# A change to a kernel

A Trainium2 kernel in Tile. Each change is traced through the code before it is run; then its result is given, and at the end why.

## The inputs

From the reference program:

~~~python
D_MODEL = 1024
BATCH = 1
SEQ = 512
DEPTH = 1
DEC_BATCH = 8
DEC_SEQ = 8
PAST_LEN = 1024
PAGE_SIZE = 128
H_RET = 8
DK_RET = 64
DV_RET = 64
D_RET = H_RET * DV_RET
RET_CHUNK = 128
H_ATT = 8
HD_ATT = 64
D_ATT = H_ATT * HD_ATT
BRANCHES = ((128, 1), (512, 4), (2048, 16))
MAX_WINDOW = 2048
Q_BLOCK = 128
D_MIX = D_RET + D_ATT
D_IN = 2 * H_RET * DK_RET + 2 * D_RET + 3 * D_ATT
D_FF = 2816
CONV_W = 3
EPS = 1e-6
kernel_name = 'hybrid_retention_dilated_attn_convffn_step'
_drawn_inputs = setup_inputs
def setup_inputs(seed: int = 0) -> dict:
    key = jax.random.key(seed)
    ks = jax.random.split(key, 20)
    win_rows = min(MAX_WINDOW, PAST_LEN)
    nrm = jax.random.normal
    f32 = jnp.float32
    return {
        'x_prompt': nrm(ks[0], (BATCH, SEQ, D_MODEL), f32),
        'x_sample': nrm(ks[1], (DEC_BATCH, DEC_SEQ, D_MODEL), f32),
        'state_ret': 0.5 * nrm(ks[2], (DEC_BATCH, H_RET, DK_RET, DV_RET), f32),
        'cache_win_k': nrm(ks[3], (DEC_BATCH, win_rows, H_ATT, HD_ATT), f32),
        'cache_win_v': nrm(ks[4], (DEC_BATCH, win_rows, H_ATT, HD_ATT), f32),
        'state_conv': nrm(ks[5], (DEC_BATCH, CONV_W - 1, D_FF), f32),
        'norm1_w': 1.0 + 0.02 * nrm(ks[6], (D_MODEL,), f32),
        'w_in': nrm(ks[7], (D_MODEL, D_IN), f32) * D_MODEL ** -0.5,
        'ret_gn_w': 1.0 + 0.02 * nrm(ks[8], (D_RET,), f32),
        'ret_gn_b': 0.02 * nrm(ks[9], (D_RET,), f32),
        'w_out': nrm(ks[10], (D_MIX, D_MODEL), f32) * D_MIX ** -0.5,
        'norm2_w': 1.0 + 0.02 * nrm(ks[11], (D_MODEL,), f32),
        'w_up': nrm(ks[12], (D_MODEL, 2 * D_FF), f32) * D_MODEL ** -0.5,
        'conv_w': nrm(ks[13], (CONV_W, D_FF), f32) * CONV_W ** -0.5,
        'conv_b': 0.02 * nrm(ks[14], (D_FF,), f32),
        'w_down': nrm(ks[15], (D_FF, D_MODEL), f32) * D_FF ** -0.5,
        'normf_w': 1.0 + 0.02 * nrm(ks[16], (D_MODEL,), f32),
    }
def setup_inputs(seed=0):
    import zlib
    import numpy as np
    out = dict(_drawn_inputs(seed))
    spreads = {}
    factors = {'ret_gn_w': 6.819, 'ret_gn_b': 6.786, 'norm2_w': 2.755, 'conv_b': 5.992, 'normf_w': 2.864}
    for name, (base, spread) in spreads.items():
        noise = np.random.default_rng([zlib.crc32(name.encode()), seed]).standard_normal(out[name].shape)
        drawn = base * np.exp(spread * noise) if base else spread * noise
        out[name] = __import__('jax').numpy.asarray(drawn.astype(out[name].dtype))
    for name, factor in factors.items():
        out[name] = (out[name] * factor).astype(out[name].dtype)
    return out
~~~

## The kernel

This version passes the check below. Parts that the changes do not touch are left out, as marked.

~~~python
import math
from contextlib import ExitStack
import numpy as np
import concourse.bass as bass
import concourse.tile as tile
from concourse import mybir
from concourse._compat import with_exitstack
F32 = mybir.dt.float32
F32R = mybir.dt.float32r
I32 = mybir.dt.int32
AF = mybir.ActivationFunctionType
OP = mybir.AluOpType
AX = mybir.AxisListType
PSUM = bass.MemoryType.PSUM
P = 128
D = 1024
NP = 512
NS = 64
T = NP + NS
H2 = T // 2
B = 8
TS = 8
PAST = 1024
H = 8
DH = 64
DFF = 2816
NF = DFF // P
KD = D // P
KEYS = 768
SK = KEYS + TS
EPS = 1e-6
C0 = 224
def _constants():
# ... lines 34 to 36 left out
    pos = np.concatenate([np.arange(NP), np.tile(np.arange(TS), B)])
# ... lines 38 to 54 left out
    ident = np.eye(P)
# ... lines 56 to 69 left out
    def bias(h, d):
        c = ((d >= 0) & (d <= 128)).astype(int) + ((d >= 0) & (d <= 512) & (d % 4 == 0)) \
            + ((d >= 0) & (d <= 2048) & (d % 16 == 0))
        return np.where(c > 0, slopes[h] * d - np.log(np.maximum(c, 1)), 1e30)
# ... lines 74 to 84 left out
class Merge:
    def __init__(self):
        self.clock, self.live, self.n = 0.0, [], 0
    def floor(self):
        return min([e["vt"] for e in self.live if e["left"] and not e["stuck"]], default=0.0)
    def add(self, gen, left=None, delay=0.0):
        self.n += 1
        self.live.append({"g": gen, "left": left, "vt": self.floor(), "at": self.clock + delay, "n": self.n,
                          "stuck": False})
    def run(self, until=None):
        while self.live and not (until and until()):
            free = [e for e in self.live if not e["stuck"]]
            assert free, "every stream waits"
            ok = [e for e in free if e["at"] <= self.clock]
            if ok:
                e = min(ok, key=lambda e: (e["left"] is not None, e["vt"] if e["left"] else e["at"], e["n"]))
            else:
                e = min(free, key=lambda e: (e["at"], e["n"]))
                self.clock = e["at"]
            try:
                c = next(e["g"])
            except StopIteration:
                self.live.remove(e)
                c = (0.0, 0.0)
            if c is None:
                e["stuck"] = True
                continue
            low = self.floor()
            for x in self.live:
                if x["stuck"]:
                    x["stuck"] = False
                    x["vt"] = max(x["vt"], low)
            self.clock += c[0]
            e["at"] = self.clock + c[1]
            if e["left"]:
                p = c[2] if len(c) > 2 else c[0]
                e["vt"] += p / e["left"]
                e["left"] = max(e["left"] - p, 2000.0)
@with_exitstack
def decoder_step(ctx, tc, a):
    nc = tc.nc
    pe, dve, act, pool, sp = nc.tensor, nc.vector, nc.scalar, nc.gpsimd, nc.sync
    ctx.enter_context(tc.manual_schedule())
    cst = ctx.enter_context(tc.tile_pool(name="cst", bufs=1))
    wp = ctx.enter_context(tc.tile_pool(name="wp", bufs=3))
    big = ctx.enter_context(tc.tile_pool(name="big", bufs=2))
    psd = ctx.enter_context(tc.tile_pool(name="psd", bufs=2, space=PSUM))
    psm = []
    def mtile():
        return psm[0].tile([P, 512], F32, name="m", tag="m")
    def dtile():
        return psd.tile([P, 1024], F32, name="d", tag="d")
    def f32(ap):
        return ap.bitcast(F32)
    def wsrc(w, m, k0, k1):
        return w.rearrange("(k p) c -> p k c", p=P)[:, k0:k1, m * P:(m + 1) * P]
    chunks = []
    IN_ORDER = [4 * sec + hp for hp in range(4) for sec in (1, 2, 0)]
    IN_ORDER += [4 * sec + hp for hp in range(4) for sec in (5, 4, 6)]
    IN_ORDER += [12 + hp for hp in range(4)]
    for m in IN_ORDER:
        chunks.append((("in", m, 0), a["w_in"], m, 0, 8))
    for m in range(8):
        chunks.append((("out", m, 0), a["w_out"], m, 0, 8))
    NFH = 11
# ... lines 150 to 159 left out
    def w_load(upto):
        while state["load"] < min(upto, len(chunks)):
            w_load_part(state["load"], 0, 8)
            state["load"] += 1
    def w_load_part(i, c0, c1):
        _, w, m, k0, k1 = chunks[i]
        if i not in raw:
            raw[i] = wp.tile([P, 8, P], F32, name="wraw", tag="wraw", bufs=3)
        c1 = min(c1, k1 - k0)
        sp.dma_start(raw[i][:, c0:c1], wsrc(w, m, k0 + c0, k0 + c1))
    def w_split_hi(i, c0=0, c1=None):
        if i >= len(chunks) or i in split and c0 == 0:
            return
        if i not in split:
            split[i] = [wp.tile([P, 8, P], F32R, name="whi", tag="whi", bufs=2), None]
        c = slice(c0, c1 or chunks[i][4] - chunks[i][3])
        act.activation(split[i][0][:, c], raw[i][:, c], AF.Copy)
    def w_split_lo(i, c0=0, c1=None):
        if i >= len(chunks) or split[i][1] is not None and c0 == 0:
            return
        if split[i][1] is None:
            split[i][1] = wp.tile([P, 8, P], F32R, name="wlo", tag="wlo", bufs=2)
        hi, lo = split[i]
        n = chunks[i][4] - chunks[i][3]
        c = slice(c0, c1 or n)
        dve.tensor_sub(lo[:, c], raw[i][:, c], f32(hi[:, c]))
        if c.stop == n:
            raw.pop(i)
    def w_split(n):
        for i in range(state["use"], n):
            w_split_hi(i)
            w_split_lo(i)
    def w_next(key):
        i = state["use"]
        assert chunks[i][0] == key, (chunks[i][0], key)
        w_split(i + 1)
        state["use"] += 1
        return i, split.pop(i)
    def dense(ps, key, xhi, xlo, k0, k1, first, last, rows=None):
        i, (hi, lo) = w_next(key)
        w_split_hi(i + 1)
        for k in range(k0, k1):
            for wt, x in ((hi, xhi), (hi, xlo), (lo, xhi)):
                for s in range(2):
                    pe.matmul(ps[:, C0 + s * H2:C0 + (s + 1) * H2], wt[:, rows[k] if rows else k - k0], x[k][:, s * H2:(s + 1) * H2],
                              start=first and k == k0 and wt is hi and x is xhi,
                              stop=last and k == k1 - 1 and wt is lo)
            if k == k0 + 1:
                w_split_lo(i + 1)
            if k == k0 + 3:
                w_load(i + 4)
            yield 738.0, 0.0
    def tok(ps):
        return ps[:, C0:C0 + T]
    ident = cst.tile([P, P], F32, name="ident")
    small = cst.tile([P, 128 + 64 + 8 + 16 + 40 + 40 + 8 + 128], F32, name="small")
# ... lines 216 to 218 left out
    def take(n):
        nonlocal o
        o += n
        return small[:, o - n:o]
# ... lines 223 to 230 left out
    vec = cst.tile([P, 112], F32, name="vec")
# ... lines 232 to 234 left out
    xT = cst.tile([P, KD, T], F32, name="xT")
    rstd_b = cst.tile([P, T], F32, name="rstd_b")
    stat = cst.tile([P, 40], F32, name="stat")
    def rows_of(j):
        return (P, slice(j * P, (j + 1) * P)) if j < 4 else (NS, slice(NP, T))
    def rsqrt_steps(dst, v, t):
        dve.tensor_scalar(dst.bitcast(I32), v.bitcast(I32), -0.5, 1597463007.0, op0=OP.mult, op1=OP.add)
        for _ in range(3):
            yield 0.0, 700.0
            dve.tensor_mul(t, dst, dst)
            dve.scalar_tensor_tensor(t, t, -0.5, v, op0=OP.mult, op1=OP.mult)
            dve.scalar_tensor_tensor(dst, t, 1.5, dst, op0=OP.add, op1=OP.mult)
    def rsqrt(dst, v, t):
        for _ in rsqrt_steps(dst, v, t):
            pass
    def rstd_cols(dst, ss, n):
        dve.tensor_scalar(ss, ss, 1.0 / n, EPS, op0=OP.mult, op1=OP.add)
        rsqrt(dst, ss, stat[:, 35:40])
    def row_broadcast(dst, cols):
        p1, p2 = mtile(), mtile()
        for j in range(5):
            r, s = rows_of(j)
            ps = p1[:, s] if j < 4 else p2[:, :NS]
            pe.transpose(ps, cols[:r, j:j + 1].to_broadcast([r, P]), ident[:r, :r])
        dve.tensor_copy(dst[:, :NP], p1)
        dve.tensor_copy(dst[:, NP:], p2[:, :NS])
    def halves():
        return [(h2, slice(h2 * 64, h2 * 64 + 64)) for h2 in range(2)]
    mg = Merge()
    xhi = big.tile([P, KD, T], F32R, name="bhi", tag="bhi", bufs=1)
    xlo = big.tile([P, KD, T], F32R, name="blo", tag="blo", bufs=1)
    xhis, xlos = [xhi[:, k] for k in range(KD)], [xlo[:, k] for k in range(KD)]
    ldx = ctx.enter_context(ExitStack())
    ld = ldx.enter_context(tc.tile_pool(name="ld", bufs=1, reuse_waits="tile"))
    psx = ldx.enter_context(tc.tile_pool(name="psx", bufs=2, space=PSUM, reuse_waits="tile"))
    xn = ld.tile([P, 5, D], F32, name="xn")
    vrows = ld.tile([P, P], F32, name="vrows")
    act.dma_start(ident, a["c_ident"])
    act.dma_start(vrows[:KD], a["norm1_w"].rearrange("(f p) -> f p", p=P))
    xq = a["x_prompt"].rearrange("a (j p) c -> p (a j) c", p=P)
    for q in range(4):
# ... lines 276 to 292 left out
    junk = ld.tile([P, 512], F32, name="junk")
    junk2 = ld.tile([P, 512], F32, name="junk2")
    def squares(j, h, eng):
        r, _ = rows_of(j)
        x = xn[:r, j, h * 512:(h + 1) * 512]
        out = (ss, ss_b)[h][:r, j:j + 1]
        if eng is act:
            act.activation(junk[:r], x, AF.Square, accum_out=out)
        else:
            dve.scalar_tensor_tensor(junk2[:r], x, 1.0, x, op0=OP.mult, op1=OP.mult, accum_out=out)
    kds, kready, scaled = {}, set(), []
    def load_kdec(hp):
        kds[hp] = cst.tile([P, T], F32, name="kdec", tag="kdec", bufs=1)
        sp.dma_start(kds[hp], a["c_kdec"][:, hp])
        yield 0.0, 3000.0
        while not scaled:
            yield None
        pool.tensor_tensor(kds[hp], kds[hp], rstd_b, op=OP.mult)
        kready.add(hp)
    split_k, wk, free = [], set(), []
    def xt_tile():
        return psx.tile([P, 1024], F32, name="px", tag="px")
    def x_split(k, ps):
        act.activation(xhi[:, k], ps[:, :T], AF.Copy, scale=n1[:, k:k + 1])
        yield 0.0, 750.0
        dve.scalar_tensor_tensor(xlo[:, k], ps[:, :T], n1[:, k:k + 1], f32(xhi[:, k]), op0=OP.mult, op1=OP.subtract)
        (dve.tensor_copy if k % 2 else act.copy)(xT[:, k], ps[:, :T])
        yield 0.0, 700.0
        split_k.append(k)
        for e in (2 * k, 2 * k + 1)[:2 if k > 2 else 0]:
            j, h = (e - 6) % 5, (e - 6) // 5
            squares(j, h, (act, dve)[e % 2])
        yield 0.0, 700.0
        free.append(k)
    def x_tiles():
        pt = xt_tile()
        pe.transpose(pt[:, :KD], vrows[:KD], ident[:KD, :KD])
        dve.tensor_copy(n1, pt[:, :KD])
        for k in range(KD):
            while k - len(free) > 1:
                yield None
            ps = xt_tile()
            for j in range(5):
                r, s = rows_of(j)
                pe.transpose(ps[:, s], xn[:r, j, k * P:(k + 1) * P], ident[:r, :r])
            mg.add(x_split(k, ps), None, 760.0)
            yield 560.0, 0.0 if k % 2 == 0 else 1000.0
        while len(free) < KD:
            yield None
        dve.tensor_add(ss, ss, ss_b)
        dve.tensor_scalar(ss, ss, 1.0 / D, EPS, op0=OP.mult, op1=OP.add)
        yield from rsqrt_steps(rstd, ss, stat[:, 35:40])
        yield 0.0, 300.0
        ps = xt_tile()
        for j in range(5):
            r, s = rows_of(j)
            pe.transpose(ps[:, s], rstd[:r, j:j + 1].to_broadcast([r, P]), ident[:r, :r])
        act.copy(rstd_b, ps[:, :T])
        scaled.append(1)
        yield 400.0, 0.0
        ps = xt_tile()
        pe.transpose(ps[:, :112], vrows[:112], ident[:112, :112])
        dve.tensor_copy(vec[:, KD:], ps[:, KD:112])
        yield 150.0, 0.0
    def w_first():
        for i, h in ((0, 0), (1, 0), (0, 1), (1, 1)):
            w_split_hi(i, 4 * h, 4 * h + 4)
            yield 0.0, 600.0
            w_split_lo(i, 4 * h, 4 * h + 4)
            wk.add((i, h))
            yield 0.0, 1500.0
    first = {}
    def in_first():
        ps = [dtile() for _ in range(2)]
        for m, p in zip(IN_ORDER, ps):
            first[m] = p
        steps = sorted(((k + 2 * i, -i, i, k) for i in range(2) for k in range(KD)))
        for _, _, i, k in steps:
            while k not in split_k or (i, k // 4) not in wk:
                yield None
            hi, lo = split[i]
            for wt, x in ((hi, xhis), (hi, xlos), (lo, xhis)):
                for s in range(2):
                    pe.matmul(ps[i][:, C0 + s * H2:C0 + (s + 1) * H2], wt[:, k], x[k][:, s * H2:(s + 1) * H2],
                              start=k == 0 and wt is hi and x is xhis, stop=k == KD - 1 and wt is lo)
            if k == KD - 1:
                state["use"] += 1
                split.pop(i)
                if i == 0:
                    w_split_hi(2)
                    w_split_lo(2)
            if i == 1 and k > 4:
                w_load(k - 1)
            yield 738.0, 0.0
    mg.add(x_tiles())
    mg.add(w_first(), None, 300.0)
    mg.add(load_kdec(0))
    mg.add(in_first(), 12000.0, 1300.0)
    mg.run()
    ldx.close()
    psm.append(ctx.enter_context(tc.tile_pool(name="psm", bufs=4, space=PSUM, reuse_waits="tile")))
    mid = ctx.enter_context(ExitStack())
    mp = mid.enter_context(tc.tile_pool(name="mid", bufs=1, reuse_waits="tile"))
    roT = mp.tile([P, 4, T], F32, name="roT")
    aoT = mp.tile([P, 4, T], F32, name="aoT")
    atp = mid.enter_context(tc.tile_pool(name="atp", bufs=2, reuse_waits="tile"))
    qbs = []
    for i in range(2):
        t = atp.tile([P, B, 32], F32, name=f"qb{i}", bufs=1)
        pool.memset(t, 0.0)
        qbs.append(t)
    rpx = mid.enter_context(ExitStack())
    rp = rpx.enter_context(tc.tile_pool(name="ret", bufs=2, reuse_waits="tile"))
    def natural(src, dst):
        p1, p2 = mtile(), mtile()
        for j in range(5):
            r, s = rows_of(j)
            pe.transpose((p1[:, s] if j < 4 else p2[:NS, :P]), src[:, s], ident)
        yield 550.0, 200.0
        act.copy(dst[:, 0:4], p1.rearrange("p (j c) -> p j c", j=4))
        dve.tensor_copy(dst[:NS, 4], p2[:NS, :P])
    def store_window(nat, which, hp):
        c = slice(hp * P, (hp + 1) * P)
        op_ = a[f"o_w{which}_p"].rearrange("a (j p) h d -> p (a j) (h d)", p=P)[:, :, c]
        sp.dma_start(op_, nat[:, 0:4])
        os_ = a[f"o_w{which}_s"]
        for b in range(B):
            sp.dma_start(os_[b, PAST:PAST + TS].rearrange("t h d -> t (h d)")[:, c], nat[b * TS:(b + 1) * TS, 4])
    R, A, ready, ret_done = {}, {}, set(), [0]
    def in_post(m, ps):
        sec, hp = m // 4, m % 4
        y = tok(ps)
        if sec == 3:
            t = atp.tile([P, T], F32, name="t3", tag="t6", bufs=2)
            dve.tensor_mul(t, y, rstd_b)
            yield 0.0, 900.0
            act.activation(t, t, AF.Silu)
            yield 0.0, 900.0
            (dve if hp == 3 else pool).tensor_tensor(roT[:, hp], roT[:, hp], t, op=OP.mult)
            ready.add(hp)
        elif sec < 4:
            while sec == 1 and hp not in kready:
                yield None
            r = R.setdefault(hp, {})
            t = rp.tile([P, T], F32, name=f"r{sec}", tag=f"r{sec}", bufs=2)
            dve.tensor_mul(t, y, kds.pop(hp) if sec == 1 else rstd_b)
            yield 0.0, 1100.0
            if sec in (1, 2):
                n = rp.tile([P, 5, P], F32, name=f"n{sec}", tag=f"n{sec}", bufs=2)
                yield from natural(t, n)
                r["kv"[sec - 1]] = n
            if sec == 1 and hp < 3:
                mg.add(load_kdec(hp + 1))
            r[sec] = t
        else:
            r = A.setdefault(hp, {})
            t = atp.tile([P, T], F32, name=f"t{sec}", tag=f"t{sec}", bufs=2)
            if sec == 4:
                dve.scalar_tensor_tensor(t, y, -(DH ** -0.5), rstd_b, op0=OP.mult, op1=OP.mult)
                yield 0.0, 1100.0
                for h2, q in halves():
                    pool.tensor_copy(qbs[hp % 2][q, :, h2 * TS:(h2 + 1) * TS],
                                     t[q, NP:].rearrange("p (b t) -> p b t", b=B))
            else:
                dve.tensor_mul(t, y, rstd_b)
                yield 0.0, 1100.0
                n = atp.tile([P, 5, P], F32, name=f"n{sec}", tag=f"n{sec}", bufs=1 if sec == 5 else 2)
                yield from natural(t, n)
                if sec == 6:
                    r["v"] = n
            r[sec] = t
            if sec > 4:
                yield 0.0, 1500.0
                store_window(n, "k" if sec == 5 else "v", hp)
    def in_proj():
        for m in IN_ORDER:
            sec, hp = m // 4, m % 4
            if m in first:
                ps = first[m]
            else:
                while hp > 1 and (sec < 3 and ret_done[0] < hp - 1 or sec > 3 and used.get(hp - 2, 0) < 6):
                    yield None
                ps = dtile()
                for c in dense(ps, ("in", m, 0), xhis, xlos, 0, KD, True, True):
                    yield c
                    if m == IN_ORDER[-1]:
                        last_in.append(1)
            mg.add(in_post(m, ps))
    sbds, s0s, qms = [], [], []
    for i in range(1):
        for lst, shape, nme in ((sbds, [P, 3, P], "sbd"), (s0s, [P, B, P], "s0"), (qms, [P, B, NS], "qm")):
            t = rp.tile(shape, F32, name=f"{nme}{i}", bufs=1)
            pool.memset(t, 0.0)
            lst.append(t)
    gst = []
    for i in range(2):
        t = rp.tile([P, 4, 10], F32, name=f"gst{i}", bufs=1)
        pool.memset(t, 1.0)
        gst.append(t)
    def retention():
        for hp in range(4):
# ... lines 494 to 502 left out
            vm = rp.tile([NS, 2, B, DH], F32, name="vm", tag="vm", bufs=1)
            pool.tensor_tensor(vm, vn[:NS, 4].rearrange("p (h e) -> p h e", h=2).unsqueeze(2)
                               .to_broadcast([NS, 2, B, DH]),
                               onehot[:NS, None, :, None].to_broadcast([NS, 2, B, DH]), op=OP.mult)
            at = rp.tile([P, 2, 4, P], F32, name="at", tag="at", bufs=1)
            for h2, q in halves():
                ps = mtile()
                for c in range(4):
                    _, s = rows_of(c)
                    pe.matmul(ps[:, s], kT[q, s], qT[q, s], start=True, stop=True)
                yield 4 * 216.0, 0.0
                dve.tensor_mul(at[:, h2], ps.rearrange("p (c i) -> p c i", c=4),
                               mask[:, None, :].to_broadcast([P, 4, P]))
            ats = rp.tile([NS, 2, NS], F32, name="ats", tag="ats", bufs=1)
            for h2, q in halves():
                ps = mtile()
                pe.matmul(ps[:NS, :NS], kT[q, NP:], qT[q, NP:], start=True, stop=True)
                dve.tensor_mul(ats[:, h2], ps[:NS, :NS], smask[:NS])
            yield 2 * 216.0, 0.0
            pS = mtile()
            for c in range(4):
                _, s = rows_of(c)
                pe.matmul(pS[:, :P], kn[:, c], vn[:, c], start=c == 0, stop=True, skip_group_check=True)
                yield 216.0, 0.0
                if c < 3:
# ... lines 528 to 530 left out
            st = rp.tile([P, DH], F32, name="st", tag="st", bufs=2)
            for h2, q in halves():
                act.activation(st[q], pS[q, q], AF.Copy, scale=fin[q, 0, hp:hp + 1])
            o1 = mtile()
            for c in range(4):
                _, s = rows_of(c)
                if c:
                    pe.matmul(o1[:, s], qT[:, s], sbd[:, c - 1], start=False, stop=False, skip_group_check=True)
                for h2, q in halves():
                    pe.matmul(o1[:, c * P + h2 * 64:c * P + h2 * 64 + 64], at[:, h2, c], vn[:, c, q],
                              start=c == 0 and h2 == 0, stop=True, skip_group_check=True)
                if c % 2:
                    yield 5 * 216.0, 0.0
# ... lines 544 to 553 left out
            cen = rp.tile([P, 10, DH], F32, name="cen", tag="cen", bufs=1)
            sq = rp.tile([P, 10, DH], F32, name="gsq", tag="gsq", bufs=1)
# ... lines 556 to 561 left out
            for r_, n0, n1_, ps in parts:
                dve.tensor_sub(cen[:r_, n0:n1_], ps[:r_, :(n1_ - n0) * DH].rearrange("p (n e) -> p n e", e=DH),
                               g[:r_, 0, n0:n1_].unsqueeze(2).to_broadcast([r_, n1_ - n0, DH]))
                pool.tensor_tensor(sq[:r_, n0:n1_], cen[:r_, n0:n1_], cen[:r_, n0:n1_], op=OP.mult)
            yield 0.0, 2800.0
            for r_, n0, n1_, ps in parts:
                dve.tensor_reduce(g[:r_, 1, n0:n1_], sq[:r_, n0:n1_], axis=AX.X, op=OP.add)
# ... lines 569 to 573 left out
            dve.tensor_scalar(g1, g1, EPS, None, op0=OP.add)
            yield from rsqrt_steps(g2, g1, g3)
            dve.tensor_mul(g2.rearrange("p (j h) -> p j h", h=2), g2.rearrange("p (j h) -> p j h", h=2),
                           gtab[:, :, hq])
            for r_, n0, n1_, ps in parts:
                dve.tensor_mul(cen[:r_, n0:n1_], cen[:r_, n0:n1_],
                               g2[:r_, n0:n1_].unsqueeze(2).to_broadcast([r_, n1_ - n0, DH]))
            ps = mtile()
            for h2, q in halves():
                pe.matmul(ps[q], kn[:NS, 4, q], vm[:, h2], start=True, stop=True)
            yield 1000.0, 200.0
            sn = rp.tile([P, B, DH], F32, name="sn", tag="sn", bufs=1)
            for h2, q in halves():
                dve.tensor_tensor(sn[q], ps[q].rearrange("p (b e) -> p b e", b=B), s0[q, :, q], op=OP.add)
            yield 0.0, 1300.0
            act.activation(sn, sn, AF.Copy, scale=fin[:, 1, hp:hp + 1])
            p1, p2 = mtile(), mtile()
            for c in range(4):
                pe.transpose(p1[:, c * P:(c + 1) * P], cen[:, 2 * c:2 * c + 2].rearrange("p n e -> p (n e)"), ident)
            pe.transpose(p2[:, :NS], cen[:NS, 8:10].rearrange("p n e -> p (n e)"), ident[:NS, :NS])
            yield 550.0, 200.0
            act.activation(roT[:, hp, :NP], p1, AF.Identity, scale=gnw[:, hp:hp + 1], bias=gnb[:, hp:hp + 1])
            act.activation(roT[:, hp, NP:], p2[:, :NS], AF.Identity, scale=gnw[:, hp:hp + 1], bias=gnb[:, hp:hp + 1])
            yield 0.0, 1200.0
            sp.dma_start(a["o_ret_s"].rearrange("b (hp x) d e -> hp (x d) b e", x=2)[hp], sn)
            ret_done[0] += 1
    half, used = {}, {}
    pbs, O, flying = {}, {}, {"p": 0, "s": 0}
    def load_bias(hp):
        for h2 in range(2):
            pbs[2 * hp + h2] = atp.tile([P, 512], F32, name="pb", tag="pb", bufs=2)
            sp.dma_start(pbs[2 * hp + h2], a["c_pbias"][2 * hp + h2])
    def attn_unit(hp, i):
        n = (i + 1) * P
        S, PT = [], []
        for h2, q in halves():
            ps = mtile()
            pe.matmul(ps[:, :n], A[hp][4][q, i * P:(i + 1) * P], A[hp][5][q, :n], start=True, stop=True)
            S.append((ps, atp.tile([P, 512], F32, name="s", tag="s", bufs=4),
                      atp.tile([P, 4], F32, name="sc", tag="sc", bufs=8)))
        yield 2 * (i + 1) * 215.0, 200.0
        for h2, (ps, s, c) in enumerate(S):
            dve.tensor_tensor_reduce(out=s[:, :n], in0=ps[:, :n], in1=pbs[2 * hp + h2][:, 512 - n:], scale=1.0,
                                     scalar=3e38, op0=OP.add, op1=OP.min, accum_out=c[:, 0:1])
        if i == 3 and hp < 3:
            load_bias(hp + 1)
        yield 0.0, n + 300.0
        for ps, s, c in S:
            act.activation(s[:, :n], s[:, :n], AF.Exp, bias=c[:, 0:1], scale=-1.0, accum_out=c[:, 1:2])
        yield 0.0, 1.7 * n + 600.0
        for ps, s, c in S:
            dve.reciprocal(c[:, 2:3], c[:, 1:2])
        for ps, s, c in S:
            pool.tensor_scalar(s[:, :n], s[:, :n], c[:, 2:3], 1.0, op0=OP.mult, op1=OP.mult)
        yield 0.0, 2.5 * n + 300.0
        for ps, s, c in S:
            ps = mtile()
            for j in range(i + 1):
                pe.transpose(ps[:, j * P:(j + 1) * P], s[:, j * P:(j + 1) * P], ident)
            PT.append((ps, atp.tile([P, 4, P], F32, name="pt", tag="pt", bufs=3)))
        yield 2 * (i + 1) * 110.0, 200.0
        for h2, (ps, pt) in enumerate(PT):
            (dve.tensor_copy if h2 else act.copy)(pt[:, :i + 1].rearrange("p j q -> p (j q)"), ps[:, :n])
        yield 0.0, n + 400.0
        if hp not in O:
            O[hp] = [mtile(), 0]
        o_ps = O[hp][0]
        for j in range(i + 1):
            for h2, q in halves():
                pe.matmul(o_ps[q, i * P:(i + 1) * P], A[hp]["v"][:, j, q], PT[h2][1][:, j], start=j == 0, stop=j == i)
        yield (i + 1) * 230.0, 200.0
        used[hp] = used.get(hp, 0) + 1
        O[hp][1] += 1
        if O[hp][1] == 4:
            act.copy(aoT[:, hp, :NP], o_ps)
            half[hp] = half.get(hp, 0) + 1
            if half[hp] == 3:
                ready.add(4 + hp)
        flying["p"] -= 1
    def attn_prompt():
        load_bias(0)
        for hp in range(4):
            for i in range(4):
                while not (hp in A and all(x in A[hp] for x in (4, 5, 6))) or flying["p"] > 1:
                    yield None
                flying["p"] += 1
                mg.add(attn_unit(hp, i))
                yield 0.0, 0.0, 2 * (i + 1) * 430.0
    kvb = []
    SW = SK + NS
    def attn_sample():
        K, V, KT, SB = {}, {}, {}, {}
        units = [(hp, g) for hp in range(4) for g in range(2)]
        def load(u, x, which):
            hp, g = units[u]
            c = a["cache_win_" + which][4 * g + x]
            t = (atp if which == "k" else kvb[0]).tile([P, 6, P], F32, name=which + "c", tag=which + "c",
                                                   bufs=3 if which == "k" else 7)
            cols = slice(hp * P, (hp + 1) * P)
            sp.dma_start(t[:, 2:6], c[512:].rearrange("(j p) h d -> p j (h d)", p=P)[:, :, cols])
            for j in range(2):
                sp.dma_start(t[:, j], c[256 * j:256 * (j + 1)].rearrange("(m u) h d -> m u (h d)", u=16)[:, 0:8, cols])
            return t
        def load_bias(hp):
            SB[hp] = kvb[0].tile([P, SK], F32, name="sb", tag="sb", bufs=1)
            sp.dma_start(SB[hp], a["c_sbias"][hp])
        def keys(u, x):
            hp, g = units[u]
            b = 4 * g + x
            kt = kvb[0].tile([P, SK], F32, name="kt", tag="kt", bufs=5)
            for w in range(2):
                ps = mtile()
                for j in range(3):
                    pe.transpose(ps[:, j * P:(j + 1) * P], K[u, x][:, 3 * w + j], ident)
                (act.copy if w else dve.tensor_copy)(kt[:, w * 384:w * 384 + 384], ps[:, :384])
            del K[u, x]
            KT[u, x] = kt
        def unit(u):
# ... lines 692 to 700 left out
            s = kvb[0].tile([P, SW], F32, name="ss", tag="ss", bufs=2)
            c = kvb[0].tile([P, 4], F32, name="ssc", tag="ssc", bufs=2)
# ... lines 703 to 716 left out
            for j in range(6):
                pe.transpose(ps[:, j * P:(j + 1) * P], s[:, j * P:(j + 1) * P], ident)
            pe.transpose(ps[:NS, KEYS:KEYS + P], s[:, SK:], ident)
            yield 770.0, 200.0
            pt = kvb[0].tile([P, 7, P], F32, name="spt", tag="spt", bufs=1)
            dve.tensor_copy(pt[:, :3].rearrange("p j q -> p (j q)"), ps[:, :384])
            act.copy(pt[:, 3:6].rearrange("p j q -> p (j q)"), ps[:, 384:KEYS])
            act.copy(pt[:NS, 6], ps[:NS, KEYS:KEYS + P])
            yield 0.0, 1000.0
            ps = mtile()
            for j in range(7):
                for x in range(4):
                    n, v = (P, V[u, x][:, j]) if j < 6 else (NS, A[hp]["v"][:NS, 4])
# ... lines 730 to 736 left out
            used[hp] = used.get(hp, 0) + 1
            ob = kvb[0].tile([P, P], F32, name="ob", tag="ob", bufs=2)
            act.copy(ob, ps[:, :P])
            flying["s"] -= 1
            yield 0.0, 500.0
            ps = mtile()
            pe.transpose(ps[:, :P], ob, ident)
            yield 110.0, 200.0
            for h2, q in halves():
                dve.tensor_copy(aoT[q, hp, NP + g * 32:NP + (g + 1) * 32].rearrange("p (b t) -> p b t", b=4),
                                ps[q, :P].rearrange("p (b x) -> p b x", b=4)[:, :, h2 * TS:(h2 + 1) * TS])
            half[hp] = half.get(hp, 0) + 1
            if half[hp] == 3:
                ready.add(4 + hp)
        loaded = {"k": 0, "v": 0}
        def ahead(n, which):
            while loaded[which] < min(n, 32):
                u, x = divmod(loaded[which], 4)
                (K if which == "k" else V)[u, x] = load(u, x, which)
                loaded[which] += 1
        while 3 not in R:
            yield None
        ahead(3, "k")
        while not kvb:
            yield None
        load_bias(0)
        for u in range(8):
            hp, g = units[u]
            for x in range(4):
                keys(u, x)
                yield 660.0, 2300.0
                ahead(4 * u + x + 4, "k")
                ahead(4 * u + x + 1, "v")
            while not (hp in A and all(y in A[hp] for y in (4, 5, 6))) or flying["s"] > 1:
                yield None
            for x in range(4):
                b = 4 * g + x
                pool.tensor_copy(KT[u, x][:, KEYS:], A[hp][5][:, NP + b * TS:NP + (b + 1) * TS])
            flying["s"] += 1
            mg.add(unit(u), None, 600.0)
            yield 0.0, 600.0, 4100.0
    last_in = []
    mg.add(in_proj(), 155e3)
    mg.add(attn_prompt(), 35e3)
    fin_ret = []
    def ret_all():
        yield from retention()
        fin_ret.append(1)
    mg.add(ret_all())
    mg.add(attn_sample(), 54e3)
    mg.run(lambda: fin_ret)
    rpx.close()
    kvx = mid.enter_context(ExitStack())
    kvb.append(kvx.enter_context(tc.tile_pool(name="kv", bufs=2, reuse_waits="tile")))
    MIX = [4, 5, 6, 7, 0, 1, 2, 3]
    def mix_split():
        for n, k in enumerate(MIX):
            while k not in ready or len(last_in) <= n:
                yield None
            src = roT[:, k] if k < 4 else aoT[:, k - 4]
            (dve.tensor_copy if n % 2 else act.copy)(xhi[:, n], src)
            yield 0.0, 600.0
            dve.tensor_sub(xlo[:, n], src, f32(xhi[:, n]))
# ... lines 800 to 807 left out
    def keep_rows():
        if copies:
            act.dma_start(*copies.pop(0))
    fp = ctx.enter_context(tc.tile_pool(name="ffn", bufs=1, reuse_waits="tile"))
    hhi = fp.tile([P, KD, T], F32R, name="hhi")
    hlo = fp.tile([P, KD, T], F32R, name="hlo")
    hhis, hlos = [hhi[:, k] for k in range(KD)], [hlo[:, k] for k in range(KD)]
    acc = fp.tile([P, T], F32, name="acc")
    csT = fp.tile([P, NF, 16], F32, name="csT")
    cout = fp.tile([P, NF, 18], F32, name="cout")
    nfw = fp.tile([P, D], F32, name="nfw")
    UE = NP + 2 + B * (TS + 2)
    ss2, ss3 = stat[:, 10:15], stat[:, 15:20]
    def sum_squares(m, last):
        if m == 0:
            act.activation(acc, xT[:, m], AF.Square)
            return None
        sq = fp.tile([P, T], F32, name="sq", tag="sq", bufs=2)
        act.activation(sq, xT[:, m], AF.Square)
        if m < last:
            pool.tensor_tensor(acc, acc, sq, op=OP.add)
        return sq
    def token_sums(dst, accs):
        dve.memset(dst, 1.0)
        ps = mtile()
        for j in range(5):
            r, s = rows_of(j)
            for n, x in enumerate(accs):
                pe.matmul(ps[:r, j:j + 1], x[:, s], ones[:, 0:1], start=n == 0, stop=n == len(accs) - 1)
        dve.tensor_copy(dst[:, 0:4], ps[:, 0:4])
        dve.tensor_copy(dst[:NS, 4:5], ps[:NS, 4:5])
    def conv_state_in():
        csn = fp.tile([18, DFF], F32, name="csn", tag="co", bufs=1)
        sp.dma_start(csn[:16], a["state_conv"].rearrange("b j f -> (b j) f"))
        yield 0.0, 6000.0
        ps = mtile()
        for f in range(NF):
            pe.transpose(ps[:, f * 16:(f + 1) * 16], csn[:16, f * P:(f + 1) * P], ident[:16, :16])
        dve.tensor_copy(csT.rearrange("p f j -> p (f j)"), ps[:, :NF * 16])
        yield 1400.0, 0.0
    def norm2():
        token_sums(ss2, [acc, sq2[0]])
        rstd_cols(stat[:, 20:25], ss2, D)
        yield 2200.0, 2500.0
        row_broadcast(rstd_b, stat[:, 20:25])
        yield 550.0, 0.0
    sq2 = [None]
    def out_proj():
        for m in range(KD):
            ps = dtile()
            yield from dense(ps, ("out", m, 0), xhis, xlos, 0, KD, True, True, MIX)
            mg.add(out_post(m, ps))
        for _ in range(1):
            yield 0.0, 0.0
    def out_post(m, ps):
            dve.tensor_add(xT[:, m], tok(ps), xT[:, m])
            yield 0.0, 900.0
            act.activation(hhi[:, m], xT[:, m], AF.Copy, scale=n2[:, m:m + 1])
            yield 0.0, 800.0
            dve.scalar_tensor_tensor(hlo[:, m], xT[:, m], n2[:, m:m + 1], f32(hhi[:, m]), op0=OP.mult,
                                     op1=OP.subtract)
            sq2[0] = sum_squares(m, KD - 1)
            if m == KD - 1:
                yield 0.0, 1500.0
                yield from norm2()
    ues = []
    for i in range(2):
        u = fp.tile([P, UE], F32, name=f"ue{i}")
        pool.memset(u[:, 0:2], 0.0)
        ues.append(u)
    def seqs(t, off, n):
        return t[:, NP + 2:UE].rearrange("p (b t) -> p b t", b=B)[:, :, off:off + n]
    def by_seq(x):
        return x.rearrange("p (b t) -> p b t", b=B)
    def up(f, ghi, glo):
        pa = dtile()
        yield from dense(pa, ("up", f, 0), hhis, hlos, 0, KD, True, True)
        pb = dtile()
        done = []
        mg.add(up_post(f, pa, pb, done, ghi, glo), None, 4000.0 if f == 0 else 0.0)
        yield from dense(pb, ("up", NF + f, 0), hhis, hlos, 0, KD, True, True)
        done.append(1)
    def up_post(f, pa, pb, done, ghi, glo):
# ... lines 891 to 896 left out
        c = fp.tile([P, UE], F32, name="cv", tag="cv", bufs=2)
# ... lines 898 to 908 left out
        g = fp.tile([P, T], F32, name="g", tag="g", bufs=2)
# ... lines 910 to 919 left out
    def conv_state_out():
        co = fp.tile([18, DFF], F32, name="co", tag="co", bufs=1)
        for f0 in range(0, NF, 4):
            ps = mtile()
            n = min(4, NF - f0)
            for f in range(f0, f0 + n):
                pe.transpose(ps[:18, (f - f0) * P:(f - f0 + 1) * P], cout[:, f], ident)
            dve.tensor_copy(co[:, f0 * P:(f0 + n) * P], ps[:18, :n * P])
            yield n * 110.0, 0.0
        sp.dma_start(a["o_conv_p"][0], co[0:2])
        sp.dma_start(a["o_conv_s"].rearrange("b j f -> (b j) f"), co[2:18])
    def rows_out(m, yn):
        ps, p2 = mtile(), mtile()
        for j in range(5):
            r, s = rows_of(j)
            pe.transpose(ps[:, s] if j < 4 else p2[:NS, :P], xT[:, m, s], ident)
        c = slice(m * P, (m + 1) * P)
        yield 550.0, 200.0
        dve.tensor_tensor(yn[:, 0:4, c], ps.rearrange("p (j c) -> p j c", j=4),
                          nfw[:, None, c].to_broadcast([P, 4, P]), op=OP.mult)
        dve.tensor_tensor(yn[:NS, 4, c], p2[:NS, :P], nfw[:NS, c], op=OP.mult)
    def g_tiles(which):
        t = big.tile([P, KD, T], F32R, name="b" + which, tag="b" + which, bufs=1)
        u = fp.tile([P, NFH - KD, T], F32R, name="g" + which, tag="g" + which)
        return [t[:, k] for k in range(KD)] + [u[:, k] for k in range(NFH - KD)]
    def down_post(m, ps, half, yn):
        dve.tensor_add(xT[:, m], tok(ps), xT[:, m])
        if half == 1:
            yield 0.0, 900.0
            sq2[0] = sum_squares(m, KD - 1)
            yield from rows_out(m, yn)
        yield 0.0, 0.0
    def feed_forward():
        yn = None
        for half in range(2):
# ... lines 955 to 957 left out
            if half == 1:
                mg.add(conv_state_out(), None, 6000.0)
                yn = fp.tile([P, 5, D], F32, name="yn")
# ... lines 961 to 969 left out
    def rest():
        yield from out_proj()
        yield from feed_forward()
# ... lines 973 to 986 left out
_INS = ['x_prompt', 'x_sample', 'state_ret', 'cache_win_k', 'cache_win_v', 'state_conv', 'norm1_w', 'w_in',
        'ret_gn_w', 'ret_gn_b', 'w_out', 'norm2_w', 'w_up', 'conv_w', 'conv_b', 'w_down', 'normf_w']
_OUTS = [('o_y_p', (1, 512, 1024)), ('o_y_s', (8, 8, 1024)), ('o_ret_p', (1, 8, 64, 64)),
# ... lines 990 to 992 left out
def kernel(**inputs):
# ... lines 994 to 1000 left out
    for name, x in given.items():
        arrays[f"in_{name}_dram"] = x
        args[name] = nc.dram_tensor(f"in_{name}_dram", x.shape, mybir.dt.from_np(x.dtype), kind="ExternalInput").ap()
    for i, (name, shape) in enumerate(_OUTS):
        args[name] = nc.dram_tensor(f"out_{i}_dram", shape, F32, kind="ExternalOutput").ap()
# ... lines 1006 to 1010 left out
~~~

## The check

Each version is built for the chip and then run in the instruction-level simulator with its race detector on. The run must end, and the outputs must be finite and agree with the reference within bounds. A version can fail by a data race, a semaphore race, a deadlock, NaN or inf, wrong values, a read of memory that it has not written, or a refusal by the build. The simulator fills memory that was never written with NaN and refuses most reads of bytes that still belong to an earlier tile. Tile gives a tile its slot at its first write; tiles of one tag take their slots in the order in which the code first writes them, while other ready work may be reordered; a deadlock over slots is found when the kernel is built. The race detector takes semaphore waits and drains, with what follows from them, as order. Queue order serves between TensorE's matmuls and transposes, except in the row-tile case below; on another engine it does not order a compute instruction's write after an earlier compute instruction's read, whatever the distance. It also counts as data races, when nothing orders them, two engines on one PSUM bank and 32-partition quadrant, reads included; two matmuls from different row tiles of one tiling mode into one bank and quadrant; and two Pool instructions in which different Q7 cores both read or both write the same 16 partitions, the cores being counted from each operand's start partition. A wait on an engine's compute instruction covers its earlier compute instructions. Most reads of SBUF or PSUM bytes last written under another tensor's name are refused, padding included.

## Change 1, to the kernel above

~~~diff
--- before.py
+++ after.py
@@ -132,6 +132,13 @@
     psm = []
     def mtile():
         return psm[0].tile([P, 512], F32, name="m", tag="m")
+    held = [0]
+    def room(n):
+        while held[0] + n > 4:
+            yield None
+        held[0] += n
+    def give(n):
+        held[0] -= n
     def dtile():
         return psd.tile([P, 1024], F32, name="d", tag="d")
     def f32(ap):
@@ -266,7 +273,8 @@
     xhis, xlos = [xhi[:, k] for k in range(KD)], [xlo[:, k] for k in range(KD)]
     ldx = ctx.enter_context(ExitStack())
     ld = ldx.enter_context(tc.tile_pool(name="ld", bufs=1, reuse_waits="tile"))
-    psx = ldx.enter_context(tc.tile_pool(name="psx", bufs=2, space=PSUM, reuse_waits="tile"))
+    psxx = ctx.enter_context(ExitStack())
+    psx = psxx.enter_context(tc.tile_pool(name="psx", bufs=2, space=PSUM, reuse_waits="tile"))
     xn = ld.tile([P, 5, D], F32, name="xn")
     vrows = ld.tile([P, P], F32, name="vrows")
     act.dma_start(ident, a["c_ident"])
@@ -347,13 +355,11 @@
         for j in range(5):
             r, s = rows_of(j)
             pe.transpose(ps[:, s], rstd[:r, j:j + 1].to_broadcast([r, P]), ident[:r, :r])
+        pe.transpose(ps[:, 640:752], vrows[:112], ident[:112, :112])
         act.copy(rstd_b, ps[:, :T])
         scaled.append(1)
-        yield 400.0, 0.0
-        ps = xt_tile()
-        pe.transpose(ps[:, :112], vrows[:112], ident[:112, :112])
-        dve.tensor_copy(vec[:, KD:], ps[:, KD:112])
-        yield 150.0, 0.0
+        dve.tensor_copy(vec[:, KD:], ps[:, 640 + KD:752])
+        yield 550.0, 0.0
     def w_first():
         for i, h in ((0, 0), (1, 0), (0, 1), (1, 1)):
             w_split_hi(i, 4 * h, 4 * h + 4)
@@ -384,13 +390,17 @@
             if i == 1 and k > 4:
                 w_load(k - 1)
             yield 738.0, 0.0
+        m = IN_ORDER[2]
+        while len(free) < KD:
+            yield None
+        first[m] = xt_tile()
+        yield from dense(first[m], ("in", m, 0), xhis, xlos, 0, KD, True, True)
     mg.add(x_tiles())
     mg.add(w_first(), None, 300.0)
     mg.add(load_kdec(0))
-    mg.add(in_first(), 12000.0, 1300.0)
+    mg.add(in_first(), 18000.0, 1300.0)
     mg.run()
     ldx.close()
-    psm.append(ctx.enter_context(tc.tile_pool(name="psm", bufs=4, space=PSUM, reuse_waits="tile")))
     mid = ctx.enter_context(ExitStack())
     mp = mid.enter_context(tc.tile_pool(name="mid", bufs=1, reuse_waits="tile"))
     roT = mp.tile([P, 4, T], F32, name="roT")
@@ -404,6 +414,7 @@
     rpx = mid.enter_context(ExitStack())
     rp = rpx.enter_context(tc.tile_pool(name="ret", bufs=2, reuse_waits="tile"))
     def natural(src, dst):
+        yield from room(2)
         p1, p2 = mtile(), mtile()
         for j in range(5):
             r, s = rows_of(j)
@@ -411,6 +422,7 @@
         yield 550.0, 200.0
         act.copy(dst[:, 0:4], p1.rearrange("p (j c) -> p j c", j=4))
         dve.tensor_copy(dst[:NS, 4], p2[:NS, :P])
+        give(2)
     def store_window(nat, which, hp):
         c = slice(hp * P, (hp + 1) * P)
         op_ = a[f"o_w{which}_p"].rearrange("a (j p) h d -> p (a j) (h d)", p=P)[:, :, c]
@@ -418,6 +430,7 @@
         os_ = a[f"o_w{which}_s"]
         for b in range(B):
             sp.dma_start(os_[b, PAST:PAST + TS].rearrange("t h d -> t (h d)")[:, c], nat[b * TS:(b + 1) * TS, 4])
+    evac = []
     R, A, ready, ret_done = {}, {}, set(), [0]
     def in_post(m, ps):
         sec, hp = m // 4, m % 4
@@ -436,6 +449,10 @@
             r = R.setdefault(hp, {})
             t = rp.tile([P, T], F32, name=f"r{sec}", tag=f"r{sec}", bufs=2)
             dve.tensor_mul(t, y, kds.pop(hp) if sec == 1 else rstd_b)
+            if m in first:
+                evac.append(m)
+            while not psm:
+                yield None
             yield 0.0, 1100.0
             if sec in (1, 2):
                 n = rp.tile([P, 5, P], F32, name=f"n{sec}", tag=f"n{sec}", bufs=2)
@@ -478,6 +495,8 @@
                     if m == IN_ORDER[-1]:
                         last_in.append(1)
             mg.add(in_post(m, ps))
+            if m in first:
+                yield 0.0, 1.0
     sbds, s0s, qms = [], [], []
     for i in range(1):
         for lst, shape, nme in ((sbds, [P, 3, P], "sbd"), (s0s, [P, B, P], "s0"), (qms, [P, B, NS], "qm")):
@@ -506,6 +525,7 @@
                                onehot[:NS, None, :, None].to_broadcast([NS, 2, B, DH]), op=OP.mult)
             at = rp.tile([P, 2, 4, P], F32, name="at", tag="at", bufs=1)
             for h2, q in halves():
+                yield from room(1)
                 ps = mtile()
                 for c in range(4):
                     _, s = rows_of(c)
@@ -513,12 +533,14 @@
                 yield 4 * 216.0, 0.0
                 dve.tensor_mul(at[:, h2], ps.rearrange("p (c i) -> p c i", c=4),
                                mask[:, None, :].to_broadcast([P, 4, P]))
+                give(1)
             ats = rp.tile([NS, 2, NS], F32, name="ats", tag="ats", bufs=1)
             for h2, q in halves():
                 ps = mtile()
                 pe.matmul(ps[:NS, :NS], kT[q, NP:], qT[q, NP:], start=True, stop=True)
                 dve.tensor_mul(ats[:, h2], ps[:NS, :NS], smask[:NS])
             yield 2 * 216.0, 0.0
+            yield from room(1)
             pS = mtile()
             for c in range(4):
                 _, s = rows_of(c)
@@ -531,6 +553,8 @@
             st = rp.tile([P, DH], F32, name="st", tag="st", bufs=2)
             for h2, q in halves():
                 act.activation(st[q], pS[q, q], AF.Copy, scale=fin[q, 0, hp:hp + 1])
+            give(1)
+            yield from room(2)
             o1 = mtile()
             for c in range(4):
                 _, s = rows_of(c)
@@ -562,6 +586,7 @@
             for r_, n0, n1_, ps in parts:
                 dve.tensor_sub(cen[:r_, n0:n1_], ps[:r_, :(n1_ - n0) * DH].rearrange("p (n e) -> p n e", e=DH),
                                g[:r_, 0, n0:n1_].unsqueeze(2).to_broadcast([r_, n1_ - n0, DH]))
+                give(1)
                 pool.tensor_tensor(sq[:r_, n0:n1_], cen[:r_, n0:n1_], cen[:r_, n0:n1_], op=OP.mult)
             yield 0.0, 2800.0
             for r_, n0, n1_, ps in parts:
@@ -578,6 +603,7 @@
             for r_, n0, n1_, ps in parts:
                 dve.tensor_mul(cen[:r_, n0:n1_], cen[:r_, n0:n1_],
                                g2[:r_, n0:n1_].unsqueeze(2).to_broadcast([r_, n1_ - n0, DH]))
+            yield from room(1)
             ps = mtile()
             for h2, q in halves():
                 pe.matmul(ps[q], kn[:NS, 4, q], vm[:, h2], start=True, stop=True)
@@ -585,8 +611,10 @@
             sn = rp.tile([P, B, DH], F32, name="sn", tag="sn", bufs=1)
             for h2, q in halves():
                 dve.tensor_tensor(sn[q], ps[q].rearrange("p (b e) -> p b e", b=B), s0[q, :, q], op=OP.add)
+            give(1)
             yield 0.0, 1300.0
             act.activation(sn, sn, AF.Copy, scale=fin[:, 1, hp:hp + 1])
+            yield from room(2)
             p1, p2 = mtile(), mtile()
             for c in range(4):
                 pe.transpose(p1[:, c * P:(c + 1) * P], cen[:, 2 * c:2 * c + 2].rearrange("p n e -> p (n e)"), ident)
@@ -594,6 +622,7 @@
             yield 550.0, 200.0
             act.activation(roT[:, hp, :NP], p1, AF.Identity, scale=gnw[:, hp:hp + 1], bias=gnb[:, hp:hp + 1])
             act.activation(roT[:, hp, NP:], p2[:, :NS], AF.Identity, scale=gnw[:, hp:hp + 1], bias=gnb[:, hp:hp + 1])
+            give(2)
             yield 0.0, 1200.0
             sp.dma_start(a["o_ret_s"].rearrange("b (hp x) d e -> hp (x d) b e", x=2)[hp], sn)
             ret_done[0] += 1
@@ -606,6 +635,7 @@
     def attn_unit(hp, i):
         n = (i + 1) * P
         S, PT = [], []
+        yield from room(2)
         for h2, q in halves():
             ps = mtile()
             pe.matmul(ps[:, :n], A[hp][4][q, i * P:(i + 1) * P], A[hp][5][q, :n], start=True, stop=True)
@@ -615,6 +645,7 @@
         for h2, (ps, s, c) in enumerate(S):
             dve.tensor_tensor_reduce(out=s[:, :n], in0=ps[:, :n], in1=pbs[2 * hp + h2][:, 512 - n:], scale=1.0,
                                      scalar=3e38, op0=OP.add, op1=OP.min, accum_out=c[:, 0:1])
+        give(2)
         if i == 3 and hp < 3:
             load_bias(hp + 1)
         yield 0.0, n + 300.0
@@ -626,6 +657,7 @@
         for ps, s, c in S:
             pool.tensor_scalar(s[:, :n], s[:, :n], c[:, 2:3], 1.0, op0=OP.mult, op1=OP.mult)
         yield 0.0, 2.5 * n + 300.0
+        yield from room(2)
         for ps, s, c in S:
             ps = mtile()
             for j in range(i + 1):
@@ -634,8 +666,10 @@
         yield 2 * (i + 1) * 110.0, 200.0
         for h2, (ps, pt) in enumerate(PT):
             (dve.tensor_copy if h2 else act.copy)(pt[:, :i + 1].rearrange("p j q -> p (j q)"), ps[:, :n])
+        give(2)
         yield 0.0, n + 400.0
         if hp not in O:
+            yield from room(1)
             O[hp] = [mtile(), 0]
         o_ps = O[hp][0]
         for j in range(i + 1):
@@ -646,6 +680,7 @@
         O[hp][1] += 1
         if O[hp][1] == 4:
             act.copy(aoT[:, hp, :NP], o_ps)
+            give(1)
             half[hp] = half.get(hp, 0) + 1
             if half[hp] == 3:
                 ready.add(4 + hp)
@@ -723,6 +758,7 @@
             act.copy(pt[:, 3:6].rearrange("p j q -> p (j q)"), ps[:, 384:KEYS])
             act.copy(pt[:NS, 6], ps[:NS, KEYS:KEYS + P])
             yield 0.0, 1000.0
+            yield from room(1)
             ps = mtile()
             for j in range(7):
                 for x in range(4):
@@ -737,14 +773,17 @@
             used[hp] = used.get(hp, 0) + 1
             ob = kvb[0].tile([P, P], F32, name="ob", tag="ob", bufs=2)
             act.copy(ob, ps[:, :P])
+            give(1)
             flying["s"] -= 1
             yield 0.0, 500.0
+            yield from room(1)
             ps = mtile()
             pe.transpose(ps[:, :P], ob, ident)
             yield 110.0, 200.0
             for h2, q in halves():
                 dve.tensor_copy(aoT[q, hp, NP + g * 32:NP + (g + 1) * 32].rearrange("p (b t) -> p b t", b=4),
                                 ps[q, :P].rearrange("p (b x) -> p b x", b=4)[:, :, h2 * TS:(h2 + 1) * TS])
+            give(1)
             half[hp] = half.get(hp, 0) + 1
             if half[hp] == 3:
                 ready.add(4 + hp)
@@ -763,7 +802,9 @@
         for u in range(8):
             hp, g = units[u]
             for x in range(4):
+                yield from room(2)
                 keys(u, x)
+                give(2)
                 yield 660.0, 2300.0
                 ahead(4 * u + x + 4, "k")
                 ahead(4 * u + x + 1, "v")
@@ -784,6 +825,9 @@
         fin_ret.append(1)
     mg.add(ret_all())
     mg.add(attn_sample(), 54e3)
+    mg.run(lambda: len(evac) == 3)
+    psxx.close()
+    psm.append(ctx.enter_context(tc.tile_pool(name="psm", bufs=4, space=PSUM, reuse_waits="tile")))
     mg.run(lambda: fin_ret)
     rpx.close()
     kvx = mid.enter_context(ExitStack())
~~~

### Trace

1. The diff in order.
- `held`, `room(n)`, `give(n)`: a trace-time counter with cap 4, matching the four one-bank `m` slots.
- `psx` moves from `ldx` to its own `psxx`. It keeps 2 slots of `[P, 1024]` F32, 4 banks.
- `x_tiles`: the vector transpose goes into columns 640:752 of the rstd tile, and one `xt_tile` disappears.
- `in_first`: a third projection, `IN_ORDER[2]`, goes into an `xt_tile`. The stream weight becomes 18000.
- `psm` opens later, after `evac` reaches 3 and `psxx.close()`.
- `in_post`: `evac.append` and a wait on `psm`. `in_proj`: a yield of 1.0 for each m in `first`.
- `room`/`give` around `mtile` use in `natural`, `retention`, `attn_unit`, sample `unit` and the `keys` caller.

2. PSUM space. `psd` has 2 slots of 4096 B per partition, 8 KiB. `psx` is also 8 KiB, total 16 KiB, which is full. `psm` needs 4 × 2 KiB and opens after `psxx.close()`, so it fits. Within PSUM the order is psd, psx, close psx, psm. Within SBUF it is ld, close ld, then mp, atp, rp. Each memory alone nests properly; only across memories do the lifetimes cross (`mid` opens before `psxx.close()`). The printed lines show no rule joining the two memories.

3. The rstd tile. The five transposes fill 0:576 and the new one fills 640:752, 112 columns, wholly inside bank 1 (512:1024). `vec[:, KD:]` has 104 columns and `ps[:, 648:752]` has 104. The vector data `vrows[:112]` is what the removed lines read, and `ld` is still open. Do `act.copy(rstd_b, ps[:, :T])` and the DVE copy collide in bank 1? Both belong to one tile, and Tile serializes two engines on one bank of a tensor. The transpose clears only written-bits, not data, and nothing accumulates in this tile. Closed.

4. The third projection. `IN_ORDER` begins 4, 8, 0, so m = 0 and chunk 2. After the sixteen steps `state["use"]` is 2, so `assert chunks[i][0] == key` holds. `w_split(3)` finds chunk 2 already split hi and lo at i = 0, k = 7. `dense` splits chunk 3, whose raw tile came from `w_load(4)` at i = 1, k = 5. `w_load(6)` at k = 3 adds nothing, because `w_load(k - 1)` already reached 6. The `whi` slot for chunk 3 is that of chunk 1, whose matmuls were emitted earlier. The output ranges 224:512 and 512:800 lie one in each bank, each starting at k = 0.

5. Can the `px` tag deadlock? After the eight x tiles only two tiles remain: rstd and `first[0]`, in either order. Each takes one slot freed by an x tile's evacuation, emitted because `len(free) == KD`. `first[0]` keeps its slot until `in_post`, and no third request follows. Closed by the removal of the old last `xt_tile`.

6. The staged start. `in_proj` adds `in_post(4)` and yields at +1; `in_post(4)` multiplies, sets `evac` to 1 and gets stuck. The same follows for 8 and 0. `kready` holds 0 already, because the first `mg.run()` ran to exhaustion. At `evac` = 3 the run stops with `in_proj` unstuck, since its last yield was timed. The assertion on `free` therefore holds in the next run, and its first timed yield from `dense` wakes the others. Does anyone call `mtile` before `psm` exists? `attn_prompt` waits on `A`, and `attn_sample` on `3 not in R`. The opening of `retention` (494 to 502) is left out; its printed uses need `kT`, `qT`, `kn`, `vn`, and `R[0]` gets those only after the `psm` wait.

7. Reads of `first[0]` after its pool closes? The only read is `dve.tensor_mul(t, y, ...)`, emitted before `evac.append`. `psm` tiles over those banks wait for that tile under `reuse_waits="tile"`.

8. Balance of the counter. `natural` is +2/−2; `at` is +1/−1 twice; `pS` is +1/−1. `o1` with its partner is +2, and `give(1)` runs per entry of `parts`. `parts` is partly left out; the ten groups of `cen` and the two row heights fit two entries. The state sum is +1/−1, the transposes +2/−2. `attn_unit` is +2/−2, +2/−2, and +1 for O with −1 at the fourth unit. Sample is +1/−1 twice.

9. Can every stream wait on `room`? Temporary holders reach their `give` through timed yields and take no further room meanwhile. O is held across units. With `flying["p"]` at most 2, only hp and hp+1 can both have O tiles, so 2 are held and 2 remain for S or PT. A three-O state would need a third hp while two are unfinished, which the flight limit excludes.

10. `ats` calls `mtile()` twice without room. Just before, the second `at` tile is multiplied on DVE and given back in the same trace stretch. Others hold at most 3, so one slot is free or freed by an already emitted DVE instruction. Each `ats` tile is consumed at once, so the second can reuse the first's slot. No dependence on a later DVE instruction arises. `keys` also consumes at once, under room 2.

11. `if hp not in O: yield from room(1); O[hp] = [mtile(), 0]` tests before a possible suspension. Could units 0 and 1 of one hp both pass the test? That requires `held` at 4 when unit 0 arrives and unit 0 still suspended when unit 1 arrives. If so, the second assignment replaces the tile, and its first 128 columns may be unwritten or the count wrong. Unit 1 must first do its PT `give(2)` and then wait n + 400 = 656. At that give `held` falls to at most 2, and its timed yield wakes unit 0, which carries an old `at` and is picked early. If unit 0 is already suspended at that give, only waiters with still older times taking both places could keep it out. The hazard is real in form; the printed timings make it improbable, though the exact schedule cannot be computed from them.

12. Step 9 rested on trace counts; physical slots need a check too. S tiles are released by DVE alone, O tiles need later matmuls. Every new roomed tile is written when at most three others are unfinished, so PE never waits for a slot whose release is emitted behind it. Later users without room (`row_broadcast`, `rows_out`, `token_sums`, `conv_state_in`, `conv_state_out`) belong to the later phase and are unaltered.

13. `kdec` has one slot. `load_kdec(1)` is added after `natural` of m = 4, and its DMA waits on the multiply by `kds[0]`, already emitted before the `psm` wait. `in_post(5)` waits in Python for `kready`. No new cycle appears.

14. Weighing: no certain fault is found. The riskiest new access is the `O[hp]` test before `room(1)`, mostly closed by unit 1's earlier `give(2)`. Next is `first[0]` in `psx`, closed by `mg.run(lambda: len(evac) == 3)` before `psxx.close()`. The forecast is a pass, with residual doubt over the O overwrite and the crossed pool lifetimes.

Verdict before the run: it passes the check (chance of passing: 77 in 100).

### Result

The version passed the check.

## Why change 1 passed

A near version deadlocked:

~~~text
DeadlockException: Deadlock detected!
Tile m_4022 (needed by I-4023, InstMatmult from kernel.py::690) is waiting for a slot of tag 'm' (without tag= or offset=, a tile's tag is its name) of pool 'psm' (bufs=4); all of that tag's slots are held by m_3709, m_4003, m_4007, m_4011.
If the tiles on a line above must be live at the same time, raise bufs= for their tag or give some of them another tag.
  line 1009, in kernel: with _tile.TileContext(nc) as tc:
~~~

From that version to this one (the hunks that bear on the fault; 14 others are left out):

~~~diff
--- before.py
+++ after.py
@@ -133,4 +133,11 @@
     def mtile():
         return psm[0].tile([P, 512], F32, name="m", tag="m")
+    held = [0]
+    def room(n):
+        while held[0] + n > 4:
+            yield None
+        held[0] += n
+    def give(n):
+        held[0] -= n
     def dtile():
         return psd.tile([P, 1024], F32, name="d", tag="d")
@@ -408,4 +415,5 @@
     rp = rpx.enter_context(tc.tile_pool(name="ret", bufs=2, reuse_waits="tile"))
     def natural(src, dst):
+        yield from room(2)
         p1, p2 = mtile(), mtile()
         for j in range(5):
@@ -415,4 +423,5 @@
         act.copy(dst[:, 0:4], p1.rearrange("p (j c) -> p j c", j=4))
         dve.tensor_copy(dst[:NS, 4], p2[:NS, :P])
+        give(2)
     def store_window(nat, which, hp):
         c = slice(hp * P, (hp + 1) * P)
@@ -610,4 +636,5 @@
         n = (i + 1) * P
         S, PT = [], []
+        yield from room(2)
         for h2, q in halves():
             ps = mtile()
@@ -619,4 +646,5 @@
             dve.tensor_tensor_reduce(out=s[:, :n], in0=ps[:, :n], in1=pbs[2 * hp + h2][:, 512 - n:], scale=1.0,
                                      scalar=3e38, op0=OP.add, op1=OP.min, accum_out=c[:, 0:1])
+        give(2)
         if i == 3 and hp < 3:
             load_bias(hp + 1)
@@ -630,4 +658,5 @@
             pool.tensor_scalar(s[:, :n], s[:, :n], c[:, 2:3], 1.0, op0=OP.mult, op1=OP.mult)
         yield 0.0, 2.5 * n + 300.0
+        yield from room(2)
         for ps, s, c in S:
             ps = mtile()
@@ -638,6 +667,8 @@
         for h2, (ps, pt) in enumerate(PT):
             (dve.tensor_copy if h2 else act.copy)(pt[:, :i + 1].rearrange("p j q -> p (j q)"), ps[:, :n])
+        give(2)
         yield 0.0, n + 400.0
         if hp not in O:
+            yield from room(1)
             O[hp] = [mtile(), 0]
         o_ps = O[hp][0]
@@ -650,4 +681,5 @@
         if O[hp][1] == 4:
             act.copy(aoT[:, hp, :NP], o_ps)
+            give(1)
             half[hp] = half.get(hp, 0) + 1
             if half[hp] == 3:
@@ -727,4 +759,5 @@
             act.copy(pt[:NS, 6], ps[:NS, KEYS:KEYS + P])
             yield 0.0, 1000.0
+            yield from room(1)
             ps = mtile()
             for j in range(7):
@@ -741,6 +774,8 @@
             ob = kvb[0].tile([P, P], F32, name="ob", tag="ob", bufs=2)
             act.copy(ob, ps[:, :P])
+            give(1)
             flying["s"] -= 1
             yield 0.0, 500.0
+            yield from room(1)
             ps = mtile()
             pe.transpose(ps[:, :P], ob, ident)
@@ -749,4 +784,5 @@
                 dve.tensor_copy(aoT[q, hp, NP + g * 32:NP + (g + 1) * 32].rearrange("p (b t) -> p b t", b=4),
                                 ps[q, :P].rearrange("p (b x) -> p b x", b=4)[:, :, h2 * TS:(h2 + 1) * TS])
+            give(1)
             half[hp] = half.get(hp, 0) + 1
             if half[hp] == 3:
@@ -767,5 +803,7 @@
             hp, g = units[u]
             for x in range(4):
+                yield from room(2)
                 keys(u, x)
+                give(2)
                 yield 660.0, 2300.0
                 ahead(4 * u + x + 4, "k")
~~~

The easiest break was the `m` tag of `psm` with `bufs=4`. Several streams take tiles there, and many tiles stay live across a yield. If four tiles are held and the code that releases one is emitted only later, a fifth first write blocks TensorE's queue ahead of that code. The rule comes from the check text and the message: a slot is taken at first write, in code order.

The near version has no `room`, and its message shows this state. m_4022, needed by I-4023 (InstMatmult), waits while m_3709, m_4003, m_4007 and m_4011 hold all four slots. By the hunk headers, `kernel.py::690` is likely the `pe.transpose` in `keys`. m_3709 is likely an `O[hp]` tile, kept over four units, and the other three likely pending tiles of other streams. The message names none of these roles.

This version delays the request with `while held[0] + n > 4: yield None`. `keys` asks for `room(2)`, and each `give` follows the emitted evacuation, so a releasing instruction already stands in the code. At most two O tiles are held together, since `flying["p"]` never exceeds 2. Two places therefore remain for S and PT pairs, and the counter itself does not lock up.

The two unroomed `ats` tiles follow a `give(1)` without a yield, and each is consumed at once.

On a chip. No chip run of this version is shown, and a pass in the simulator leaves that open.

The trace in hindsight. Steps 9 and 12 decided the forecast: at most two O tiles leave two of four places, and a roomed tile is written with at most three others unfinished. Step 10 rightly closed the unroomed `ats` pair.

The pass settles step 2's doubt that `mid` opens before `psxx.close()`: the build accepts the crossed lifetimes.

Step 11's `if hp not in O` before `yield from room(1)` still stands in the passing version. The pass shows only that this fixed trace schedule produced no failure from it; another set of delays is not run.

Step 8 inferred two entries in the left-out `parts`. Step 6 inferred the left-out opening of `retention` from its printed uses.

To carry over. When interleaved streams share a PSUM tag, count the tiles whose release is not yet emitted at each new first write, long-held accumulators included. With a reservation counter, also check that its holders can always proceed and that no test made before the wait goes stale.
